# Prologue rework: the transposed activations copied out of PSUM by two engines, earlier vector transposes, and reordered norm and modulation steps

A Trainium2 kernel in raw Bass, reviewed for correctness before it was run.

## The reference

~~~python
import math
import jax, jax.numpy as jnp
from jax import lax
import numpy as np
D_MODEL = 1024
BATCH = 1
SEQ = 512
DEPTH = 2
DEC_BATCH = 8
DEC_SEQ = 8
PAST_LEN = 4096
PAGE_SIZE = 128
D_MIX = D_MODEL
D_HALF = D_MIX // 2
LRU_HEADS = 8
LRU_HEAD_DIM = D_HALF // LRU_HEADS
LRU_CONV = 4
RG_C = 8.0
SC_CONV = 3
FFN_CONV = 3
D_FF = 2816
N_IN = 5 * D_HALF
EPS = 1e-6
kernel_name = "hybrid_rglru_shortconv_convffn_step"
def rmsnorm(x, g):
    xf = x.astype(jnp.float32)
    y = xf * lax.rsqrt(jnp.mean(xf * xf, axis=-1, keepdims=True) + EPS)
    return (y * g.astype(jnp.float32)).astype(x.dtype)
def causal_conv(x, buf, w):
    K = w.shape[0]
    T = x.shape[1]
    xp = jnp.concatenate([buf.astype(x.dtype), x], axis=1)
    y = xp[:, 0:T] * w[0]
    for k in range(1, K):
        y = y + xp[:, k:k + T] * w[k]
    return y, xp[:, T:]
def block_diag(x, w, b):
    B_, T_, _ = x.shape
    xh = x.reshape(B_, T_, LRU_HEADS, LRU_HEAD_DIM)
    y = jnp.einsum('bthi,hij->bthj', xh, w).reshape(B_, T_, D_HALF)
    return y + b
def rglru(x, r, i, lam, h0):
    xf = x.astype(jnp.float32)
    rf = r.astype(jnp.float32)
    if_ = i.astype(jnp.float32)
    log_a = -RG_C * rf * jax.nn.softplus(-lam.astype(jnp.float32))
    a = jnp.exp(log_a)
    mult = jnp.sqrt(-jnp.expm1(2.0 * log_a))
    b = mult * (if_ * xf)
    b = b.at[:, 0].add(a[:, 0] * h0.astype(jnp.float32))
    def comb(left, right):
        a1, b1 = left
        a2, b2 = right
        return a1 * a2, a2 * b1 + b2
    _, h = lax.associative_scan(comb, (a, b), axis=1)
    return h.astype(x.dtype), h[:, -1].astype(h0.dtype)
def layer(x, c, st_h, st_lc, st_sc, st_fc,
          w_ada, b_ada, norm1_g, norm2_g, w_in, lru_conv_w, lru_conv_b,
          lru_wa, lru_ba, lru_wx, lru_bx, lru_lambda, sc_conv_w, w_out,
          ffn_w_up, ffn_conv_w, ffn_w_down):
    mod = (jax.nn.silu(c) @ w_ada + b_ada)[:, None, :]
    sh1, sc1, g1, sh2, sc2, g2 = jnp.split(mod, 6, axis=-1)
    hn = rmsnorm(x, norm1_g) * (1.0 + sc1) + sh1
    proj = hn @ w_in
    xl, gl, bs, cs, hs = jnp.split(proj, 5, axis=-1)
    xc, new_lc = causal_conv(xl, st_lc, lru_conv_w)
    xc = xc + lru_conv_b
    r = jax.nn.sigmoid(block_diag(xc, lru_wa, lru_ba))
    ig = jax.nn.sigmoid(block_diag(xc, lru_wx, lru_bx))
    h_seq, h_last = rglru(xc, r, ig, lru_lambda, st_h)
    lru_out = h_seq * jax.nn.gelu(gl)
    zc, new_sc = causal_conv(cs * hs, st_sc, sc_conv_w)
    sc_out = bs * zc
    mix = jnp.concatenate([lru_out, sc_out], axis=-1) @ w_out
    x = x + g1 * mix
    hn2 = rmsnorm(x, norm2_g) * (1.0 + sc2) + sh2
    u, v = jnp.split(hn2 @ ffn_w_up, 2, axis=-1)
    uc, new_fc = causal_conv(u, st_fc, ffn_conv_w)
    x = x + g2 * ((jax.nn.gelu(uc) * v) @ ffn_w_down)
    return x, h_last, new_lc, new_sc, new_fc
def run_trunk(x, c, st_h, st_lc, st_sc, st_fc, w_ada, b_ada, norm1_g, norm2_g,
              w_in, lru_conv_w, lru_conv_b, lru_wa, lru_ba, lru_wx, lru_bx,
              lru_lambda, sc_conv_w, w_out, ffn_w_up, ffn_conv_w, ffn_w_down,
              final_g):
    hs, lcs, scs, fcs = [], [], [], []
    for l in range(DEPTH):
        x, h, lc, sc, fc = layer(
            x, c, st_h[l], st_lc[l], st_sc[l], st_fc[l],
            w_ada[l], b_ada[l], norm1_g[l], norm2_g[l], w_in[l], lru_conv_w[l],
            lru_conv_b[l], lru_wa[l], lru_ba[l], lru_wx[l], lru_bx[l],
            lru_lambda[l], sc_conv_w[l], w_out[l], ffn_w_up[l], ffn_conv_w[l],
            ffn_w_down[l])
        hs.append(h); lcs.append(lc); scs.append(sc); fcs.append(fc)
    y = rmsnorm(x, final_g)
    return y, jnp.stack(hs), jnp.stack(lcs), jnp.stack(scs), jnp.stack(fcs)
def setup_inputs(seed: int = 0) -> dict:
    key = jax.random.key(seed)
    ks = iter(jax.random.split(key, 40))
    nrm = lambda shape, s: jax.random.normal(next(ks), shape, jnp.float32) * s
    d = {}
    d["x_prompt"] = nrm((BATCH, SEQ, D_MODEL), 1.0)
    d["x_sample"] = nrm((DEC_BATCH, DEC_SEQ, D_MODEL), 1.0)
    d["c_prompt"] = nrm((BATCH, D_MODEL), 1.0)
    d["c_sample"] = nrm((DEC_BATCH, D_MODEL), 1.0)
    d["state_lru_h"] = nrm((DEPTH, DEC_BATCH, D_HALF), 0.5)
    d["state_lru_conv"] = nrm((DEPTH, DEC_BATCH, LRU_CONV - 1, D_HALF), 0.5)
    d["state_sc_conv"] = nrm((DEPTH, DEC_BATCH, SC_CONV - 1, D_HALF), 0.5)
    d["state_ffn_conv"] = nrm((DEPTH, DEC_BATCH, FFN_CONV - 1, D_FF), 0.5)
    d["w_ada"] = nrm((DEPTH, D_MODEL, 6 * D_MODEL), 0.5 * D_MODEL ** -0.5)
    d["b_ada"] = nrm((DEPTH, 6 * D_MODEL), 0.01)
    d["norm1_g"] = 1.0 + nrm((DEPTH, D_MODEL), 0.01)
    d["norm2_g"] = 1.0 + nrm((DEPTH, D_MODEL), 0.01)
    d["w_in"] = nrm((DEPTH, D_MODEL, N_IN), D_MODEL ** -0.5)
    d["lru_conv_w"] = nrm((DEPTH, LRU_CONV, D_HALF), LRU_CONV ** -0.5)
    d["lru_conv_b"] = nrm((DEPTH, D_HALF), 0.01)
    d["lru_wa"] = nrm((DEPTH, LRU_HEADS, LRU_HEAD_DIM, LRU_HEAD_DIM), LRU_HEAD_DIM ** -0.5)
    d["lru_ba"] = nrm((DEPTH, D_HALF), 0.01)
    d["lru_wx"] = nrm((DEPTH, LRU_HEADS, LRU_HEAD_DIM, LRU_HEAD_DIM), LRU_HEAD_DIM ** -0.5)
    d["lru_bx"] = nrm((DEPTH, D_HALF), 0.01)
    u = jax.random.uniform(next(ks), (DEPTH, D_HALF), jnp.float32, 0.9, 0.999)
    a0 = u ** (1.0 / RG_C)
    d["lru_lambda"] = jnp.log(a0) - jnp.log1p(-a0)
    d["sc_conv_w"] = nrm((DEPTH, SC_CONV, D_HALF), SC_CONV ** -0.5)
    d["w_out"] = nrm((DEPTH, D_MIX, D_MODEL), D_MIX ** -0.5)
    d["ffn_w_up"] = nrm((DEPTH, D_MODEL, 2 * D_FF), D_MODEL ** -0.5)
    d["ffn_conv_w"] = nrm((DEPTH, FFN_CONV, D_FF), FFN_CONV ** -0.5)
    d["ffn_w_down"] = nrm((DEPTH, D_FF, D_MODEL), D_FF ** -0.5)
    d["final_g"] = 1.0 + nrm((D_MODEL,), 0.01)
    return d
def reference(x_prompt, x_sample, c_prompt, c_sample, state_lru_h, state_lru_conv,
              state_sc_conv, state_ffn_conv, w_ada, b_ada, norm1_g, norm2_g, w_in,
              lru_conv_w, lru_conv_b, lru_wa, lru_ba, lru_wx, lru_bx, lru_lambda,
              sc_conv_w, w_out, ffn_w_up, ffn_conv_w, ffn_w_down, final_g):
    dt = x_prompt.dtype
    p_h = jnp.zeros((DEPTH, BATCH, D_HALF), dt)
    p_lc = jnp.zeros((DEPTH, BATCH, LRU_CONV - 1, D_HALF), dt)
    p_sc = jnp.zeros((DEPTH, BATCH, SC_CONV - 1, D_HALF), dt)
    p_fc = jnp.zeros((DEPTH, BATCH, FFN_CONV - 1, D_FF), dt)
    y_prompt, nh_p, nlc_p, nsc_p, nfc_p = run_trunk(
        x_prompt, c_prompt, p_h, p_lc, p_sc, p_fc, w_ada, b_ada, norm1_g, norm2_g,
        w_in, lru_conv_w, lru_conv_b, lru_wa, lru_ba, lru_wx, lru_bx, lru_lambda,
        sc_conv_w, w_out, ffn_w_up, ffn_conv_w, ffn_w_down, final_g)
    y_sample, nh_s, nlc_s, nsc_s, nfc_s = run_trunk(
        x_sample, c_sample, state_lru_h, state_lru_conv, state_sc_conv,
        state_ffn_conv, w_ada, b_ada, norm1_g, norm2_g, w_in, lru_conv_w,
        lru_conv_b, lru_wa, lru_ba, lru_wx, lru_bx, lru_lambda, sc_conv_w, w_out,
        ffn_w_up, ffn_conv_w, ffn_w_down, final_g)
    return (y_prompt, y_sample, nh_p, nlc_p, nsc_p, nfc_p, nh_s, nlc_s, nsc_s, nfc_s)
_drawn_inputs = setup_inputs
def setup_inputs(seed=0):
    import zlib
    import numpy as np
    out = dict(_drawn_inputs(seed))
    spreads = {}
    factors = {'norm1_g': 3.772,
     'norm2_g': 26.719,
     'lru_ba': 43.319,
     'lru_bx': 30.467,
     'final_g': 31.062,
     'lru_conv_b': 4.554}
    for name, (base, spread) in spreads.items():
        noise = np.random.default_rng([zlib.crc32(name.encode()), seed]).standard_normal(out[name].shape)
        drawn = base * np.exp(spread * noise) if base else spread * noise
        out[name] = __import__('jax').numpy.asarray(drawn.astype(out[name].dtype))
    for name, factor in factors.items():
        out[name] = (out[name] * factor).astype(out[name].dtype)
    return out
~~~

## The kernel before

This version passed the check below.

Parts that the change does not touch are left out, as marked.

~~~python
from contextlib import ExitStack
import concourse.bass as bass
from concourse import mybir
F32 = mybir.dt.float32
F32R = mybir.dt.float32r
ALU = mybir.AluOpType
ACT = mybir.ActivationFunctionType
P = 128
EPS = 1e-6
RG_C = 8.0
def hybrid_trunk_kernel(nc, a, o):
    L, D = a["w_ada"].shape[:2]
    SEQ = a["x_prompt"].shape[1]
    NB, TS = a["x_sample"].shape[:2]
    DH = a["lru_lambda"].shape[1]
    DFF = a["ffn_conv_w"].shape[2]
    HD = a["lru_wa"].shape[2]
    KX, KH, KF = D // P, DH // P, DFF // P
    HALF = (SEQ + NB * TS) // 2
    HP, HB = SEQ // 2, NB // 2
    HS = HALF - HP
    TOK = 2 * HALF
    PADS = 3
    SB0, SW = PADS + SEQ, PADS + TS
    PADW = SB0 + NB * SW
    NJ = 1 + NB
    GROUPS = [8, 8, KF - 16]
    NST_ = NB * TS
    assert (KX, KH, KF, HALF, NJ) == (8, 4, 22, 288, 9)
    V_BADA, V_N1, V_N2, V_CW, V_CB, V_BA, V_BX, V_LAM, V_SW = 0, 48, 56, 64, 80, 84, 88, 92, 96
    V_FW, V_SH, V_SLC, V_SSC, V_SF, V_SP, V_NSP, VN = 108, 174, 206, 302, 366, 718, 722, 726
    VT = [(0, 108, 4, 0), (1, 98, 4, 108), (2, 96, 4, 206), (3, 64, 4, 302),
          (4, 128, 5, 0), (5, 128, 5, 128), (6, 96, 5, 256)]
    N_LCS, N_SCS, N_HS, N_LCP, N_SCP, N_HP, N_FP, N_FS, NN = 0, 96, 160, 192, 204, 212, 216, 260, 612
    NST = [(0, 96), (96, 96), (192, 68), (260, 128), (388, 128), (516, 96)]
    NSO = [("lru_conv_s", 0, 0, 96, 0), ("sc_conv_s", 1, 0, 64, 0), ("lru_h_s", 1, 64, 32, 0),
# ... lines 37 to 39 left out
    T_CS, T_HS, T_BS, T_GL, T_WOUT = 4, 8, 12, 16, 20
    T_UP, T_DN = [28, 52, 76], [44, 68, 88]
    TL, PL = 96, 48
    MOD_SH1, MOD_G1, MOD_SH2, MOD_SC2, MOD_G2 = 0, 16, 24, 32, 40
    MOD_SC1 = 8
    with ExitStack() as ctx:
        def sb(name, shape, dt=F32):
            return ctx.enter_context(nc.sbuf_tensor(name, shape, dt))
        def sem(name):
            return ctx.enter_context(nc.semaphore(name))
        X = sb("X", [P, KX, 2, HALF])
        NH = sb("norm_hi", [P, KX, 2, HALF], F32R)
        NL = sb("norm_lo", [P, KX, 2, HALF], F32R)
        MH = sb("mid_hi", [P, 8, 2, HALF], F32R)
        ML = sb("mid_lo", [P, 8, 2, HALF], F32R)
        RAW = sb("w_raw", [P, 2, 8, 256])
        WH = sb("w_hi", [P, 2, 8, 256], F32R)
        WL = sb("w_lo", [P, 2, 8, 256], F32R)
        AW = sb("ada_w", [P, 2048])
        CT = sb("silu_c", [P, KX, 32])
        VEC = sb("vec", [P, L, VN])
        CUR = sb("vec_now", [P, VN])
        MOD = sb("mod", [P, 6 * KX, NJ])
        GS = sb("gain", [P, KX, NJ])
        BNEXT = sb("bias_next", [P, 16])
        ADS = sb("ada_rows", [P, 512])
        BLK = sb("gate_w", [P, 2, KH, P])
        IDN = sb("ident", [P, P])
        ONE = sb("ones", [P, P])
        AVG = sb("avg", [P, 1])
        EPST = sb("eps", [P, 1])
        STD = sb("std", [P, 6])
        RST = sb("rstd", [P, 6])
        NS = sb("new_states", [P, NN])
        SMALL = sb("small", [P, 160])
        XTMP = sb("x_tmp", [P, 2, NST_])
        WORK = sb("work", [P, 15 * PADW])
        def wk(i):
            return WORK[:, i * PADW:(i + 1) * PADW]
        CIN = [wk(0), wk(1)]
        XC = [wk(2 + c) for c in range(KH)]
        Z = [wk(6 + c) for c in range(KH)]
        TR, TI, TT = wk(10), wk(11), wk(12)
        HID = [wk(13), wk(14)]
        UC, GE = [wk(2), wk(3)], [wk(4), wk(5)]
        ACC = wk(14)[:, 0:TOK]
        SQ = [wk(11)[:, 0:TOK], wk(12)[:, 0:TOK]]
        SQ0 = [NS[:, 0:TOK], CUR[:, 0:TOK]]
        RSS = wk(4)[:, 0:TOK]
        T1 = [wk(3)[:, 0:TOK], wk(5)[:, 0:TOK]]
        DIAG = WORK[:, 13 * PADW:13 * PADW + 6 * P].rearrange("p (i n) -> p i n", i=6)
        NSR = WORK[:, 7 * PADW:7 * PADW + 6 * P].rearrange("p (i n) -> p i n", i=6)
        FGB = WORK[:, 0:D]
        XROW = WORK[:, 0:6 * D].rearrange("p (a n) -> p a n", a=6)
        VROW = WORK[:, 6 * D:6 * D + 15 * P].rearrange("p (a n) -> p a n", a=15)
        RAWF = [RAW[:, i].rearrange("p k n -> p (k n)") for i in range(2)]
        EARLY = [(AW[:], None), (RAWF[0], None), (RAWF[1], None), (WORK[:, 0:2048], None), (WORK[:, 2048:4096], None),
                 (WORK[:, 4096:6144], None), (AW[:], 0), (WORK[:, 0:2048], 3)]
        YROW = [RAW[:, i // 2].rearrange("p k n -> p (k n)")[:, (i % 2) * D:(i % 2 + 1) * D] for i in range(4)] \
            + [AW[:, 0:D], AW[:, D:2 * D]]
        PS = ctx.enter_context(nc.psum_tensor("ps", [P, 8, 512], F32))
        B_R, B_I, B_MISC, B_ADA = 4, 5, 6, 7
        def halves(t):
            return t[:, 0:TOK].rearrange("p (h n) -> p h n", h=2)
        def pr(t3):
# ... lines 105 to 107 left out
        def pp(t):
            return t[:, PADS:SB0].rearrange("p (h n) -> p h n", h=2)
        def spad(t):
            return t[:, SB0:PADW].rearrange("p (b n) -> p b n", b=NB)
        def sp4(t):
            return t[:, SB0:PADW].rearrange("p (h b n) -> p h b n", h=2, b=HB)[:, :, :, PADS:SW]
        def slot(s):
            return PS[:, 2 * s:2 * s + 2, 0:HALF]
        def perseq(v):
# ... lines 117 to 123 left out
        ada_w_full, ada_slices = sem("ada_w_full"), sem("ada_slices")
        ada_rows_ready, ada_cols_done, mod_ready = sem("ada_rows_ready"), sem("ada_cols_done"), sem("mod_ready")
        blk_full, gate_done, gate_read, xc_ready = sem("blk_full"), sem("gate_done"), sem("gate_read"), sem("xc_ready")
        lru_act, m2_ready, scan_ready = sem("lru_act"), sem("m2_ready"), sem("scan_ready")
        conv_out, gelu_out = sem("conv_out"), sem("gelu_out")
        lru_prod, prod_hi, mid_ready = sem("lru_prod"), sem("prod_hi"), sem("mid_ready")
        norm_f, norm_hi, norm_ready = sem("norm_f"), sem("norm_hi_ready"), sem("norm_ready")
        x_ready, sq_ready, acc_ready = sem("x_ready"), sem("sq_ready"), sem("acc_ready")
        stat_done, std_ready, diag_ready, rs_done = sem("stat_done"), sem("std_ready"), sem("diag_ready"), sem("rs_done")
        ns_ready, ns_rows, ns_out, ns_stored = sem("ns_ready"), sem("ns_rows"), sem("ns_out"), sem("ns_stored")
        dve_step, act_step, pool_step = sem("dve_step"), sem("act_step"), sem("pool_step")
        c_in, x_in, ident_ready = sem("c_in"), sem("x_in"), sem("ident_ready")
        c_cols, c_sig, c_ready, v_cols, v_ready = sem("c_cols"), sem("c_sig"), sem("c_ready"), sem("v_cols"), sem("v_ready")
        x_cols, lam_e = sem("x_cols"), sem("lam_e")
        fg_in, y_cols, y_rows, y_out = sem("fg_in"), sem("y_cols"), sem("y_rows"), sem("y_out")
        early_full = [sem(f"early_full{k}") for k in range(KX)]
        v_in = [sem(f"v_in{l}") for l in range(L)]
        t1_ready, rs_copied, ns_read = sem("t1_ready"), sem("rs_copied"), sem("ns_read")
        NVEC = 16
        block = ctx.enter_context(nc.Block())
        def done(l, t):
            return l * TL + t + 5
        def read(l, t):
            return l * (TL // 2) + t // 2 + 2
        def vectors(engine, l):
# ... lines 149 to 151 left out
            for i, r, src in (
# ... lines 153 to 161 left out
                    (4, 0, fs[0:128]), (5, 0, fs[128:256]), (6, 0, fs[256:352])):
                engine.dma_start(VROW[r:r + src.shape[0], 7 * l + i, :], src).then_inc(v_in[l], 16)
        @block.sync
        def _(sp):
            for r, src in ((0, a["c_prompt"]), (8, a["c_sample"])):
                src = src.rearrange("b (k p) -> (b k) p", p=P)
                sp.dma_start(VROW[r:r + src.shape[0], 14, :], src).then_inc(c_in, 16)
            sp.dma_start(XROW[:, 0:4, :], a["x_prompt"][0].rearrange("(a p) n -> p a n", p=P)).then_inc(x_in, 16)
            xs = a["x_sample"].rearrange("b t n -> (b t) n")
# ... lines 171 to 173 left out
            for k, (dst, after) in enumerate(EARLY):
                if k == 3:
                    sp.wait_ge(x_cols, KX)
                if after is not None:
                    sp.wait_ge(ada_slices, after + 2)
                sp.dma_start(dst, ada0[k, :, 0:2048]).then_inc(early_full[k], 16)
            sp.wait_ge(ada_slices, 4)
            def load(p, s, src):
                src = src.rearrange("o (k p) c -> p (o k) c", p=P)
# ... lines 183 to 217 left out
        def _(pool):
            pool.sem_inc(ns_stored, 1)
            nc.gpsimd.memset(IDN[:], 0.0).then_inc(pool_step, 1)
            pool.wait_ge(pool_step, 1)
            nc.gpsimd.affine_select(out=IDN[:], in_=IDN[:], compare_op=ALU.not_equal, fill=1.0, base=0,
# ... lines 223 to 229 left out
            def ada_load(n, l, r, k):
                chunk = l * KX + k
                pool.wait_ge(ada_slices, n + 1)
                pool.dma_start(AW[:], a["w_ada"].rearrange("l (k p) c -> (l k) p c", p=P)
                               [bass.ds(chunk, 1), :, r * 2048:(r + 1) * 2048]
# ... lines 235 to 255 left out
        def _(pe):
            T = nc.tensor
# ... lines 258 to 268 left out
            def tile(pair, i, xh, xl, order, ready=None):
# ... lines 270 to 272 left out
                for j, k in enumerate(order):
                    if ready is not None:
                        pe.wait_ge(ready[0], ready[1] + (j + 1))
                    last = chunk(i, i % 2, k, xh, xl, j == 0, j == len(order) - 1)
                last.then_inc(tile_done, 1)
            def first_quad(pair, ready, rs):
                half = KX // 2
                for k, tiles in [(k, range(4)) for k in range(half)] + \
# ... lines 281 to 283 left out
                    for i in tiles:
# ... lines 285 to 292 left out
                        if k == KX - 1:
                            last.then_inc(tile_done, 1)
            def ada_slice(n, k):
                src = EARLY[k][0] if n is None else AW
# ... lines 297 to 300 left out
                for g in range(4):
                    last = T.matmul(PS[32 * g:32 * g + 32, B_ADA, :], CT[:, k, :], src[:, g * 512:(g + 1) * 512],
                                    start=(k == 0), stop=(k == KX - 1))
                last.then_inc(ada_slices, 1)
            def ada_turn(m):
                pe.wait_ge(ada_rows_ready, m)
                for q in range(4):
                    last = T.transpose(PS[:, B_MISC, q * P:(q + 1) * P], ADS[:, q * P:(q + 1) * P], IDN[:])
                last.then_inc(ada_cols_done, 1)
            def norm_stats(m):
                pe.wait_ge(acc_ready, m)
                for i, h, t0, w in token_tiles():
                    last = T.matmul(PS[0:w, B_ADA, i:i + 1], ACC[:, h * HALF + t0:h * HALF + t0 + w], AVG[:],
                                    start=True, stop=True)
                last.then_inc(stat_done, 1)
            def norm_spread(m):
                pe.wait_ge(diag_ready, m)
                for i, h, t0, w in token_tiles():
                    last = T.matmul(PS[:, 6 + h, t0:t0 + w], ONE[0:w, :], DIAG[0:w, i, 0:w], start=True, stop=True)
                last.then_inc(rs_done, 1)
            pe.wait_ge(ident_ready, 4)
            pe.wait_ge(c_in, 32)
            T.transpose(PS[:, B_MISC, 0:72], VROW[0:72, 14, :], IDN[0:72, 0:72]).then_inc(c_cols, 1)
            pe.wait_ge(x_in, 48)
            for k in range(KX):
                if k >= 2:
                    pe.wait_ge(x_ready, k - 1)
                for i, h, t0, w in token_tiles():
                    last = T.transpose(PS[:, 2 * (k % 2) + h, t0:t0 + w], XROW[0:w, i, k * P:(k + 1) * P], IDN[0:w, 0:w])
                last.then_inc(x_cols, 1)
            norm_stats(1)
            pe.wait_ge(c_ready, 1)
            pe.wait_ge(std_ready, 1)
            for k in range(KX):
                ada_slice(None, k)
                if k == 2:
                    for l in range(L):
                        pe.wait_ge(v_in[l], 16 * NVEC)
                        if l:
                            pe.wait_ge(v_ready, 2 * l)
                        for i, n, b, c in VT:
                            last = T.transpose(PS[:, b, c:c + n], VROW[0:n, 7 * l + i, :], IDN[0:n, 0:n])
                        last.then_inc(v_cols, 1)
            ada_turn(1)
            with pe.Fori(0, L) as l:
                pe.wait_ge(mod_ready, l * 3 + 1)
                norm_spread(l * 2 + 1)
                first_quad(l * PL, l * 16, l * 2 + 1)
                for t in range(4, T_UP[0]):
                    if t < T_WOUT:
                        tile(l * PL + t // 4 * 2, t % 4, NH, NL, range(KX))
                    else:
                        tile(l * PL + t // 4 * 2, t % 4, MH, ML, [4, 5, 6, 7, 0, 1, 2, 3],
                             (mid_ready, l * 30) if t == T_WOUT else None)
                    if t in (12, 20):
                        if t == 12:
# ... lines 357 to 364 left out
                    if t in (9, 11, 13, 15):
# ... lines 366 to 373 left out
                        for m, b in ((0, B_R), (1, B_I)):
                            T.matmul(PS[:, b, :], BLK[:, m, c, :], XC[c][:, PADS:SB0], start=True, stop=True)
                            T.matmul(PS[:, B_MISC, m * NST_:(m + 1) * NST_], BLK[:, m, c, :],
                                     spad(XC[c])[:, :, PADS:SW], start=True, stop=True).then_inc(gate_done, 1)
                pe.wait_ge(ada_rows_ready, l * 3 + 4)
                norm_stats(l * 2 + 2)
# ... lines 380 to 383 left out
                for g, K in enumerate(GROUPS):
# ... lines 385 to 393 left out
                    if g == 2:
                        pe.wait_ge(ns_ready, l + 1)
                        pe.wait_ge(mod_ready, l * 3 + 4)
                        for i, (c0, n) in enumerate(NST):
                            last = T.transpose(PS[0:n, B_MISC if i < 4 else B_R, (i % 4) * P:(i % 4 + 1) * P],
                                               NS[:, c0:c0 + n], IDN[:])
                        last.then_inc(ns_rows, 1)
                        for i in range(4):
                            tile(l * PL + T_DN[g] // 2 + 2, i, MH, ML, range(K))
# ... lines 403 to 405 left out
            for i, h, t0, w in token_tiles():
# ... lines 407 to 409 left out
                for k in range(KX):
                    last = T.transpose(PS[0:w, 2 * s + k // 4, (k % 4) * P:(k % 4 + 1) * P], X[:, k, h, t0:t0 + w], IDN[:])
                last.then_inc(y_cols, 1)
        @block.scalar
        def _(act):
            A = nc.scalar.activation
            vectors(act, 0)
            def split(l, n, q=0):
                s = n % 2
                act.wait_ge(raw_full[s], l * (8 * PL) + q * 16 + 16 * (n // 2 + 1))
                act.wait_ge(tile_done, l * TL + q * 4 + (2 * n + 2))
                A(WH[:, s], RAW[:, s], ACT.Copy).then_inc(hi_done, 1)
            def ada_rows(m, first=False):
                act.wait_ge(ada_slices, m * 8 + 1)
                if not first:
                    act.wait_ge(ada_cols_done, m - 1)
                A(ADS[:], PS[:, B_ADA, :], ACT.Copy).then_inc(ada_rows_ready, 1)
            def std(m):
                act.wait_ge(stat_done, m)
                A(STD[:, 0:4], PS[:, B_ADA, 0:4], ACT.Sqrt, bias=EPST[:])
                A(STD[0:HS, 4:6], PS[0:HS, B_ADA, 4:6], ACT.Sqrt, bias=EPST[0:HS, :]).then_inc(std_ready, 1)
            def square(n, m, sq=SQ):
                act.wait_ge(x_ready, n + (m + 1))
                A(halves(sq[m % 2]), X[:, m], ACT.Square).then_inc(sq_ready, 1)
            def norm_round(m, n, sh):
                for k in range(KX):
                    act.wait_ge(t1_ready, n + (k + 1))
                    if k == 1:
                        A(halves(RSS), PS[:, 6:8, 0:HALF], ACT.Copy).then_inc(rs_copied, 1)
                    A(pr(NH[:, k]), pr(halves(T1[k % 2])), ACT.Identity, scale=GS[:, k, 0:1], bias=MOD[:, sh + k, 0:1])
                    act.wait_ge(norm_f, n + (k + 1))
                    A(NH[:, k, :, HP:HALF], halves(HID[k % 2])[:, :, HP:HALF], ACT.Copy).then_inc(norm_hi, 1)
            act.wait_ge(c_cols, 1)
            A(SMALL[:, 0:72], PS[:, B_MISC, 0:72], ACT.Sigmoid).then_inc(c_sig, 1)
            act.preload_act_table(ACT.Sqrt)
            for k in range(KX):
                square(0, k, SQ0)
            std(1)
            for l in range(L):
                act.wait_ge(v_cols, l + 1)
                A(VEC[:, l, 0:366], PS[:, 4, 0:366], ACT.Copy).then_inc(v_ready, 1)
                A(VEC[:, l, 366:718], PS[:, 5, 0:352], ACT.Copy).then_inc(v_ready, 1)
            act.wait_ge(v_ready, 2 * L)
            for l in range(L):
                A(SMALL[:, 80 + 4 * l:84 + 4 * l], VEC[:, l, V_LAM:V_LAM + 4], ACT.Abs).then_inc(act_step, 1)
            act.wait_ge(act_step, L)
            A(SMALL[:, 88:96], SMALL[:, 80:88], ACT.Exp, scale=-1.0).then_inc(lam_e, 1)
            split(0, 0)
            ada_rows(1, first=True)
            with act.Fori(0, L) as l:
                split(l, 1)
                norm_round(l * 2 + 1, l * 16, MOD_SH1)
                for c in range(KH):
                    act.wait_ge(tile_done, done(l, c))
                    if c >= 2:
                        act.wait_ge(xc_ready, l * 4 + (c - 1))
                    A(pp(CIN[c % 2]), pr(slot(c)), ACT.Copy)
                    A(sp4(CIN[c % 2]), sm(slot(c)), ACT.Copy).then_inc(psum_free[c % 2], 1)
                    if c == 1:
                        split(l, 2)
                split(l, 3)
                act.wait_ge(ns_stored, l + 1)
                for c in range(KH):
                    act.wait_ge(tile_done, done(l, T_CS + c))
                    A(pp(Z[c]), pr(slot(c % 2)), ACT.Copy)
                    A(sp4(Z[c]), sm(slot(c % 2)), ACT.Copy).then_inc(psum_free[c % 2], 1)
                    if c == 1:
                        split(l, 4)
                split(l, 5)
                def gates(c):
# ... lines 480 to 488 left out
                    A(TT[:, PADS:], TR[:, PADS:], ACT.Tanh, scale=CUR[:, V_SP + c:V_SP + c + 1])
                    A(TR[:, PADS:], TR[:, PADS:], ACT.Exp, scale=CUR[:, V_NSP + c:V_NSP + c + 1]).then_inc(lru_act, 1)
                    act.wait_ge(m2_ready, l * 4 + (c + 1))
                    A(TT[:, PADS:], TT[:, PADS:], ACT.Sqrt).then_inc(lru_act, 1)
                def sc_round(c):
                    act.wait_ge(psum_free[c % 2], read(l, T_BS + c))
                    A(MH[:, 4 + c], halves(HID[c % 2]), ACT.Copy).then_inc(prod_hi, 1)
                gates(0)
                split(l, 6)
# ... lines 498 to 508 left out
                for c in range(KH):
                    act.wait_ge(tile_done, done(l, T_GL + c))
                    if c >= 2:
                        act.wait_ge(lru_prod, l * 4 + (c - 1))
                    A(CIN[c % 2][:, PADS:PADS + TOK].rearrange("p (h n) -> p h n", h=2), slot(c % 2),
                      ACT.Gelu_apprx_tanh).then_inc(psum_free[c % 2], 1)
                    if c == 1:
                        split(l, 10)
                    act.wait_ge(lru_prod, l * 4 + (c + 1))
                    A(MH[:, c], halves(HID[c % 2]), ACT.Copy).then_inc(prod_hi, 1)
                ada_rows(l * 3 + 3)
                split(l, 11)
                act.preload_act_table(ACT.Sqrt)
                for m in range(KX):
                    if m == 7:
                        ada_rows(l * 3 + 4)
                    square(l * 16 + 8, m)
                    if m in (1, 3, 5):
                        split(l, 12 + m // 2)
                std(l * 2 + 2)
                split(l, T_UP[0] // 2 + 1)
                act.preload_act_table(ACT.Gelu_apprx_tanh)
                norm_round(l * 2 + 2, l * 16 + 8, MOD_SH2)
                def up_quad(g, q, made, v_slot):
                    if v_slot == 0:
                        split(l, T_UP[g] // 2 + 1, q)
                    for e in range(2):
                        act.wait_ge(tile_done, l * TL + q * 4 + (T_UP[g] + e + 5))
                        A(pp(CIN[e]), pr(slot(e)), ACT.Copy)
                        A(sp4(CIN[e]), sm(slot(e)), ACT.Copy).then_inc(psum_free[e], 1)
                    split(l, T_UP[g] // 2 + 2, q)
                    for e in range(2):
                        act.wait_ge(conv_out, l * KF + q * 2 + (made + e + 1))
                        A(GE[e][:, PADS:], UC[e][:, PADS:], ACT.Gelu_apprx_tanh).then_inc(gelu_out, 1)
                    for e in range(2):
                        act.wait_ge(psum_free[e], l * PL + q * 2 + (T_UP[g] // 2 + 3))
# ... lines 545 to 547 left out
                for g, K in enumerate(GROUPS):
                    if g:
                        act.preload_act_table(ACT.Gelu_apprx_tanh)
                    else:
                        up_quad(0, 0, 0, 2)
                    with act.Fori(1 if g == 0 else 0, K // 2) as q:
                        up_quad(g, q, made, 0)
                    nd = T_DN[g] // 2
                    split(l, nd + 1)
                    if g < 2:
                        for n in range(nd + 2, nd + 5):
                            split(l, n)
                    else:
                        act.preload_act_table(ACT.Sqrt)
                        for m in range(KX):
                            square(l * 16 + 16, m)
                            if m in (1, 3):
                                split(l, nd + 2 + m // 2)
                            if m == 5:
                                split(l, PL)
                            if m == 4:
                                act.wait_ge(ns_rows, l + 1)
                                for i, (c0, n) in enumerate(NST):
                                    A(NSR[0:n, i, :], PS[0:n, B_MISC if i < 4 else B_R, (i % 4) * P:(i % 4 + 1) * P],
                                      ACT.Copy).then_inc(ns_read, 1)
                        std(l * 2 + 3)
                    made += K
        @block.vector
        def _(dve):
            V = nc.vector
            class Steps:
                base, n = 0, 0
                def __call__(self, ins):
                    ins.then_inc(dve_step, 1)
                    self.n += 1
                    dve.wait_ge(dve_step, self.base + self.n)
            step = Steps()
            dve.sem_inc(lo_done, 2)
# ... lines 586 to 591 left out
            def low(dst_lo, src, hi, signal):
                V.tensor_tensor(dst_lo, src, hi.bitcast(F32), ALU.subtract).then_inc(signal, 1)
            def product(row, g2, g4, src, signal):
                V.tensor_tensor(pr(halves(row)), g2, pr(src), ALU.mult)
                V.tensor_tensor(sm(halves(row)), g4, sm(src), ALU.mult).then_inc(signal, 1)
            def modulation(m, c0, bias):
                dve.wait_ge(ada_cols_done, m)
                out = MOD[:, c0:c0 + 16, :].rearrange("p (g q) j -> p g q j", g=4)
# ... lines 600 to 602 left out
            def gains(c0, v):
                step(V.tensor_scalar(GS[:], MOD[:, c0:c0 + KX, :], 1.0, None, ALU.add))
                g = CUR[:, v:v + KX].rearrange("p (k u) -> p k u", u=1).broadcast_to([P, KX, NJ])
                step(V.tensor_tensor(GS[:], GS[:], g, ALU.mult))
            def sum_square(n, m, sq=SQ):
                dve.wait_ge(sq_ready, n + (m + 1))
                if m == 0:
                    ins = V.tensor_copy(ACC, sq[0])
# ... lines 611 to 614 left out
                else:
                    ins.then_inc(acc_ready, 1)
            def rstd(m):
                dve.wait_ge(std_ready, m)
                step(V.reciprocal(RST[:], STD[:]))
            def diag(m):
# ... lines 621 to 623 left out
            def normalise(m, n, sh):
                def scaled(k):
                    rs = PS[:, 6:8, 0:HALF] if k < 2 else halves(RSS)
                    V.tensor_tensor(halves(T1[k % 2]), X[:, k], rs, ALU.mult).then_inc(t1_ready, 1)
                    dve.wait_ge(t1_ready, n + (k + 1))
                dve.wait_ge(rs_done, m)
# ... lines 630 to 641 left out
            def residual(wait, s, xm, mod, free, signal=None):
# ... lines 643 to 645 left out
                tmp = XTMP[:, s].rearrange("p (h b t) -> p h b t", h=2, t=TS)
                V.tensor_tensor(tmp, sm(slot(s)), perseq(mod(1, NJ)), ALU.mult).then_inc(psum_free[s], 1)
                dve.wait_ge(psum_free[s], free)
                ins = V.tensor_tensor(sm(xm), sm(xm), tmp, ALU.add)
                if signal is None:
                    step(ins)
                else:
                    ins.then_inc(signal, 1)
            def conv3(out, row, w):
                step(V.tensor_scalar(out[:, PADS:], row[:, PADS:], w(2), None, ALU.mult))
                for k in range(2):
                    ins = V.scalar_tensor_tensor(out=out[:, PADS:], in0=row[:, k + 1:PADW - 2 + k], scalar=w(k),
                                                 in1=out[:, PADS:], op0=ALU.mult, op1=ALU.add)
                    if k == 0:
                        step(ins)
                return ins
            step(V.memset(CT[:], 0.0))
            step(V.memset(STD[:], 1.0))
            dve.wait_ge(c_sig, 1)
            step(V.tensor_tensor(CT[:, :, 0], PS[:, B_MISC, 0:8], SMALL[:, 0:8], ALU.mult))
            (V.tensor_tensor(CT[:, :, 1:NJ], PS[:, B_MISC, 8:72].rearrange("p (b k) -> p k b", k=KX),
                                 SMALL[:, 8:72].rearrange("p (b k) -> p k b", k=KX), ALU.mult)).then_inc(c_ready, 1)
            for k in range(KX):
                dve.wait_ge(x_cols, k + 1)
                V.tensor_copy(X[:, k], slot(k % 2)).then_inc(x_ready, 1)
                if k:
                    sum_square(0, k - 1, SQ0)
            sum_square(0, KX - 1, SQ0)
            dve.wait_ge(lam_e, 1)
            E, Zs, Z2, Q, M0 = (SMALL[:, c:c + 8] for c in (88, 96, 104, 112, 120))
            step(V.tensor_scalar(Q, E, 2.0, None, ALU.add))
            step(V.reciprocal(Q, Q))
            step(V.tensor_tensor(Zs, E, Q, ALU.mult))
            step(V.tensor_tensor(Z2, Zs, Zs, ALU.mult))
            step(V.tensor_scalar(Q, Z2, 1.0 / 17, None, ALU.mult))
            for d in (15, 13, 11, 9, 7, 5, 3):
                step(V.scalar_tensor_tensor(out=Q, in0=Q, scalar=1.0 / d, in1=Z2, op0=ALU.add, op1=ALU.mult))
            step(V.scalar_tensor_tensor(out=Q, in0=Q, scalar=1.0, in1=Zs, op0=ALU.add, op1=ALU.mult))
            for l in range(L):
                m0, q0 = M0[:, 4 * l:4 * l + 4], Q[:, 4 * l:4 * l + 4]
                step(V.tensor_scalar(m0, VEC[:, l, V_LAM:V_LAM + 4], -1.0, 0.0, ALU.mult, ALU.max))
                step(V.scalar_tensor_tensor(out=m0, in0=q0, scalar=2.0, in1=m0, op0=ALU.mult, op1=ALU.add))
                step(V.tensor_scalar(VEC[:, l, V_SP:V_SP + 4], m0, RG_C, None, ALU.mult))
                step(V.tensor_scalar(VEC[:, l, V_NSP:V_NSP + 4], m0, -RG_C, None, ALU.mult))
            split(0, 0)
            modulation(1, MOD_SH1, VEC[:, 0, 0:16])
            dve.wait_ge(ada_slices, KX + 1)
            for row in CIN + [TR, TI]:
                step(V.memset(row[:, 0:PADS], 0.0))
            for row in Z + [TR, TI]:
                step(V.memset(spad(row)[:, :, 0:PADS], 0.0))
            step(V.tensor_copy(CUR[:], VEC[:, 0, :]))
            dve.wait_ge(mod_ready, 1)
            gains(MOD_SC1, V_N1)
            before = step.n
            with dve.Fori(0, L) as l:
                step.base, step.n = l * DVE_STEPS + before, 0
                after = l * -1 + (L - 1)
                rstd(l * 2 + 1)
                diag(l * 2 + 1)
                split(l, 1)
                normalise(l * 2 + 1, l * 16, MOD_SH1)
                slc = CUR[:, V_SLC:V_SLC + 96].rearrange("p (b k c) -> p b k c", k=3, c=KH)
                nlcs = NS[:, N_LCS:N_LCS + 96].rearrange("p (b k c) -> p b k c", k=3, c=KH)
                nlcp = NS[:, N_LCP:N_LCP + 12].rearrange("p (k c) -> p k c", c=KH)
                for c in range(KH):
                    row, s = CIN[c % 2], c % 2
                    step(V.tensor_copy(spad(row)[:, :, 0:3], slc[:, :, :, c]))
                    dve.wait_ge(psum_free[s], read(l, c))
                    V.tensor_copy(nlcp[:, :, c], row[:, SB0 - 3:SB0])
                    V.tensor_copy(nlcs[:, :, :, c], spad(row)[:, :, SW - 3:SW])
                    cw = [CUR[:, V_CW + 4 * k + c:V_CW + 4 * k + c + 1] for k in range(4)]
                    out = XC[c][:, PADS:]
                    step(V.tensor_scalar(out, row[:, PADS:], cw[3], CUR[:, V_CB + c:V_CB + c + 1], ALU.mult, ALU.add))
# ... lines 720 to 735 left out
                def c_times_h(c):
# ... lines 737 to 739 left out
                    V.tensor_tensor(pp(Z[c]), pp(Z[c]), pr(slot(s)), ALU.mult)
                    V.tensor_tensor(sp4(Z[c]), sp4(Z[c]), sm(slot(s)), ALU.mult).then_inc(psum_free[s], 1)
                    dve.wait_ge(psum_free[s], read(l, T_HS + c))
                    V.tensor_copy(NS[:, N_SCP:N_SCP + 8].rearrange("p (k c) -> p k c", c=KH)[:, :, c], Z[c][:, SB0 - 2:SB0])
# ... lines 744 to 764 left out
                def short_conv(c):
                    s = c % 2
                    step(conv3(CIN[0], Z[c], lambda k: CUR[:, V_SW + 4 * k + c:V_SW + 4 * k + c + 1]))
                    dve.wait_ge(tile_done, done(l, T_BS + c))
                    product(HID[s], pp(CIN[0]), sp4(CIN[0]), slot(s), psum_free[s])
                    dve.wait_ge(prod_hi, l * 30 + (c + 1))
                    low(ML[:, 4 + c], halves(HID[s]), MH[:, 4 + c], mid_ready)
                c_times_h(0)
                c_times_h(1)
                lru_m2(0)
                c_times_h(2)
                lru_scan(0)
                split(l, 6)
                c_times_h(3)
                lru_m2(1)
                lru_scan(1)
                split(l, 7)
                short_conv(0)
                modulation(l * 3 + 2, 16, CUR[:, 16:32])
                short_conv(1)
                split(l, 8)
                lru_m2(2)
                short_conv(2)
                lru_scan(2)
                short_conv(3)
                split(l, 9)
                lru_m2(3)
                lru_scan(3)
                for c in range(KH):
                    s = c % 2
                    dve.wait_ge(psum_free[s], read(l, T_GL + c))
                    gl = CIN[s][:, PADS:PADS + TOK].rearrange("p (h n) -> p h n", h=2)
                    product(HID[s], pp(XC[c]), sp4(XC[c]), gl, lru_prod)
                    if c == 1:
# ... lines 799 to 844 left out
                for g, K in enumerate(GROUPS):
# ... lines 846 to 872 left out
                    else:
                        V.tensor_copy(XTMP[:, 0, 0:1], NS[:, 0:1]).then_inc(ns_ready, 1)
                        dve.wait_ge(ns_ready, l + 1)
                        split(l, nd + 1)
                        step(V.tensor_copy(CUR[:], VEC[:, bass.ds(after, 1), :].rearrange("p o n -> p (o n)")))
                        dve.wait_ge(mod_ready, l * 3 + 4)
                        gains(MOD_SC1, V_N1)
                        for m in range(KX):
                            residual(done(l, T_DN[g] + m), m % 2, X[:, m], lambda a_, b_, m=m: MOD[:, MOD_G2 + m, a_:b_],
                                     read(l, T_DN[g] + m), x_ready)
                            if m:
                                sum_square(l * 16 + 16, m - 1)
                            if m in (1, 3):
                                split(l, nd + 2 + m // 2)
                            if m == 5:
                                split(l, PL)
                        sum_square(l * 16 + 16, KX - 1)
                    made += K
                assert step.n == DVE_STEPS, step.n
            step.base, step.n = L * DVE_STEPS + before, 0
            dve.wait_ge(std_ready, 2 * L + 1)
            step(V.reciprocal(RST[:], STD[:]))
            dve.wait_ge(fg_in, 16)
            for i, h, t0, w in token_tiles():
                s = i % 3
                dve.wait_ge(y_cols, i + 1)
                V.scalar_tensor_tensor(out=YROW[i][0:w].rearrange("p (b n) -> p b n", b=2), in0=PS[0:w, 2 * s:2 * s + 2, :],
                                       scalar=RST[0:w, i:i + 1], in1=FGB[0:w].rearrange("p (b n) -> p b n", b=2),
                                       op0=ALU.mult, op1=ALU.mult).then_inc(y_rows, 1)
UP_STEPS = 6
DVE_STEPS = 180
_OUT = ["y_prompt", "y_sample", "new_lru_h_p", "new_lru_conv_p", "new_sc_conv_p", "new_ffn_conv_p",
        "new_lru_h_s", "new_lru_conv_s", "new_sc_conv_s", "new_ffn_conv_s"]
_INS = ["x_prompt", "x_sample", "c_prompt", "c_sample", "state_lru_h", "state_lru_conv", "state_sc_conv",
# ... lines 907 to 909 left out
def kernel(**inputs):
# ... lines 911 to 915 left out
    for name in _INS:
        arrays["in_" + name] = x = np.ascontiguousarray(inputs[name])
        a[name] = nc.dram_tensor("in_" + name, x.shape, mybir.dt.from_np(x.dtype), kind="ExternalInput").ap()
    L, DB, _, DH = inputs["state_lru_conv"].shape
    DFF = inputs["state_ffn_conv"].shape[3]
# ... lines 921 to 923 left out
    for name, shape in zip(_OUT, shapes):
        o[name] = nc.dram_tensor("out_" + name, tuple(shape), F32, kind="ExternalOutput").ap()
# ... lines 926 to 929 left out
~~~

## The change

The change shortens the start of the kernel. The copies of the eight transposed X chunks out of PSUM are split between the Vector engine (even chunks) and the Scalar engine (odd chunks, signalled by the new `x_copied`). The parameter transposes of both layers move ahead of the first norm statistics, into separate banks so that they need not wait for each other. Reciprocals, pad memsets, the first weight split and one modulation step also move, so that each engine does the work others wait on as early as it can.

~~~diff
--- before.py
+++ after.py
@@ -134,8 +134,9 @@
         dve_step, act_step, pool_step = sem("dve_step"), sem("act_step"), sem("pool_step")
         c_in, x_in, ident_ready = sem("c_in"), sem("x_in"), sem("ident_ready")
         c_cols, c_sig, c_ready, v_cols, v_ready = sem("c_cols"), sem("c_sig"), sem("c_ready"), sem("v_cols"), sem("v_ready")
         x_cols, lam_e = sem("x_cols"), sem("lam_e")
+        x_copied = sem("x_copied")
         fg_in, y_cols, y_rows, y_out = sem("fg_in"), sem("y_cols"), sem("y_rows"), sem("y_out")
         early_full = [sem(f"early_full{k}") for k in range(KX)]
         v_in = [sem(f"v_in{l}") for l in range(L)]
         t1_ready, rs_copied, ns_read = sem("t1_ready"), sem("rs_copied"), sem("ns_read")
@@ -323,25 +324,24 @@
             T.transpose(PS[:, B_MISC, 0:72], VROW[0:72, 14, :], IDN[0:72, 0:72]).then_inc(c_cols, 1)
             pe.wait_ge(x_in, 48)
             for k in range(KX):
                 if k >= 2:
-                    pe.wait_ge(x_ready, k - 1)
+                    pe.wait_ge(x_copied if k % 2 else x_ready, k // 2)
                 for i, h, t0, w in token_tiles():
                     last = T.transpose(PS[:, 2 * (k % 2) + h, t0:t0 + w], XROW[0:w, i, k * P:(k + 1) * P], IDN[0:w, 0:w])
                 last.then_inc(x_cols, 1)
+            for l in range(L):
+                pe.wait_ge(v_in[l], 16 * NVEC)
+                if l:
+                    pe.wait_ge(x_ready, KX // 2)
+                for i, n, b, c in VT:
+                    last = T.transpose(PS[:, b - 4 * l, c:c + n], VROW[0:n, 7 * l + i, :], IDN[0:n, 0:n])
+                last.then_inc(v_cols, 1)
             norm_stats(1)
             pe.wait_ge(c_ready, 1)
             pe.wait_ge(std_ready, 1)
             for k in range(KX):
                 ada_slice(None, k)
-                if k == 2:
-                    for l in range(L):
-                        pe.wait_ge(v_in[l], 16 * NVEC)
-                        if l:
-                            pe.wait_ge(v_ready, 2 * l)
-                        for i, n, b, c in VT:
-                            last = T.transpose(PS[:, b, c:c + n], VROW[0:n, 7 * l + i, :], IDN[0:n, 0:n])
-                        last.then_inc(v_cols, 1)
             ada_turn(1)
             with pe.Fori(0, L) as l:
                 pe.wait_ge(mod_ready, l * 3 + 1)
                 norm_spread(l * 2 + 1)
@@ -427,11 +427,11 @@
             def std(m):
                 act.wait_ge(stat_done, m)
                 A(STD[:, 0:4], PS[:, B_ADA, 0:4], ACT.Sqrt, bias=EPST[:])
                 A(STD[0:HS, 4:6], PS[0:HS, B_ADA, 4:6], ACT.Sqrt, bias=EPST[0:HS, :]).then_inc(std_ready, 1)
-            def square(n, m, sq=SQ):
+            def square(n, m):
                 act.wait_ge(x_ready, n + (m + 1))
-                A(halves(sq[m % 2]), X[:, m], ACT.Square).then_inc(sq_ready, 1)
+                A(halves(SQ[m % 2]), X[:, m], ACT.Square).then_inc(sq_ready, 1)
             def norm_round(m, n, sh):
                 for k in range(KX):
                     act.wait_ge(t1_ready, n + (k + 1))
                     if k == 1:
@@ -442,21 +442,30 @@
             act.wait_ge(c_cols, 1)
             A(SMALL[:, 0:72], PS[:, B_MISC, 0:72], ACT.Sigmoid).then_inc(c_sig, 1)
             act.preload_act_table(ACT.Sqrt)
             for k in range(KX):
-                square(0, k, SQ0)
+                if k % 2:
+                    act.wait_ge(x_cols, k + 1)
+                    A(X[:, k], slot(1), ACT.Copy).then_inc(x_copied, 1)
+                    act.wait_ge(x_copied, k // 2 + 1)
+                else:
+                    act.wait_ge(x_ready, k // 2 + 1)
+                if k >= 2:
+                    act.wait_ge(dve_step, k + 1)
+                A(halves(SQ0[k % 2]), X[:, k], ACT.Square).then_inc(sq_ready, 1)
             std(1)
             for l in range(L):
                 act.wait_ge(v_cols, l + 1)
-                A(VEC[:, l, 0:366], PS[:, 4, 0:366], ACT.Copy).then_inc(v_ready, 1)
-                A(VEC[:, l, 366:718], PS[:, 5, 0:352], ACT.Copy).then_inc(v_ready, 1)
+                A(VEC[:, l, 0:366], PS[:, 4 - 4 * l, 0:366], ACT.Copy).then_inc(v_ready, 1)
+                A(VEC[:, l, 366:718], PS[:, 5 - 4 * l, 0:352], ACT.Copy).then_inc(v_ready, 1)
             act.wait_ge(v_ready, 2 * L)
             for l in range(L):
                 A(SMALL[:, 80 + 4 * l:84 + 4 * l], VEC[:, l, V_LAM:V_LAM + 4], ACT.Abs).then_inc(act_step, 1)
             act.wait_ge(act_step, L)
             A(SMALL[:, 88:96], SMALL[:, 80:88], ACT.Exp, scale=-1.0).then_inc(lam_e, 1)
+            act.preload_act_table(ACT.Sqrt)
+            ada_rows(1, first=True)
             split(0, 0)
-            ada_rows(1, first=True)
             with act.Fori(0, L) as l:
                 split(l, 1)
                 norm_round(l * 2 + 1, l * 16, MOD_SH1)
                 for c in range(KH):
@@ -521,9 +530,9 @@
                 act.preload_act_table(ACT.Sqrt)
                 for m in range(KX):
                     if m == 7:
                         ada_rows(l * 3 + 4)
-                    square(l * 16 + 8, m)
+                    square(l * 16 + 4, m)
                     if m in (1, 3, 5):
                         split(l, 12 + m // 2)
                 std(l * 2 + 2)
                 split(l, T_UP[0] // 2 + 1)
@@ -559,9 +568,9 @@
                             split(l, n)
                     else:
                         act.preload_act_table(ACT.Sqrt)
                         for m in range(KX):
-                            square(l * 16 + 16, m)
+                            square(l * 16 + 12, m)
                             if m in (1, 3):
                                 split(l, nd + 2 + m // 2)
                             if m == 5:
                                 split(l, PL)
@@ -665,10 +674,11 @@
             step(V.tensor_tensor(CT[:, :, 0], PS[:, B_MISC, 0:8], SMALL[:, 0:8], ALU.mult))
             (V.tensor_tensor(CT[:, :, 1:NJ], PS[:, B_MISC, 8:72].rearrange("p (b k) -> p k b", k=KX),
                                  SMALL[:, 8:72].rearrange("p (b k) -> p k b", k=KX), ALU.mult)).then_inc(c_ready, 1)
             for k in range(KX):
-                dve.wait_ge(x_cols, k + 1)
-                V.tensor_copy(X[:, k], slot(k % 2)).then_inc(x_ready, 1)
+                if k % 2 == 0:
+                    dve.wait_ge(x_cols, k + 1)
+                    V.tensor_copy(X[:, k], slot(0)).then_inc(x_ready, 1)
                 if k:
                     sum_square(0, k - 1, SQ0)
             sum_square(0, KX - 1, SQ0)
             dve.wait_ge(lam_e, 1)
@@ -686,23 +696,26 @@
                 step(V.tensor_scalar(m0, VEC[:, l, V_LAM:V_LAM + 4], -1.0, 0.0, ALU.mult, ALU.max))
                 step(V.scalar_tensor_tensor(out=m0, in0=q0, scalar=2.0, in1=m0, op0=ALU.mult, op1=ALU.add))
                 step(V.tensor_scalar(VEC[:, l, V_SP:V_SP + 4], m0, RG_C, None, ALU.mult))
                 step(V.tensor_scalar(VEC[:, l, V_NSP:V_NSP + 4], m0, -RG_C, None, ALU.mult))
-            split(0, 0)
+            rstd(1)
             modulation(1, MOD_SH1, VEC[:, 0, 0:16])
-            dve.wait_ge(ada_slices, KX + 1)
-            for row in CIN + [TR, TI]:
-                step(V.memset(row[:, 0:PADS], 0.0))
-            for row in Z + [TR, TI]:
-                step(V.memset(spad(row)[:, :, 0:PADS], 0.0))
             step(V.tensor_copy(CUR[:], VEC[:, 0, :]))
             dve.wait_ge(mod_ready, 1)
             gains(MOD_SC1, V_N1)
+            dve.wait_ge(ada_slices, KX + 1)
+            for row in Z:
+                V.memset(spad(row)[:, :, 0:PADS], 0.0)
+            for row in (TR, TI):
+                V.memset(row[:, 0:PADS], 0.0)
+                V.memset(spad(row)[:, :, 0:PADS], 0.0)
+            V.memset(CIN[0][:, 0:PADS], 0.0)
+            step(V.memset(CIN[1][:, 0:PADS], 0.0))
+            split(0, 0)
             before = step.n
             with dve.Fori(0, L) as l:
                 step.base, step.n = l * DVE_STEPS + before, 0
                 after = l * -1 + (L - 1)
-                rstd(l * 2 + 1)
                 diag(l * 2 + 1)
                 split(l, 1)
                 normalise(l * 2 + 1, l * 16, MOD_SH1)
                 slc = CUR[:, V_SLC:V_SLC + 96].rearrange("p (b k c) -> p b k c", k=3, c=KH)
@@ -777,11 +790,11 @@
                 split(l, 6)
                 c_times_h(3)
                 lru_m2(1)
                 lru_scan(1)
+                modulation(l * 3 + 2, 16, CUR[:, 16:32])
                 split(l, 7)
                 short_conv(0)
-                modulation(l * 3 + 2, 16, CUR[:, 16:32])
                 short_conv(1)
                 split(l, 8)
                 lru_m2(2)
                 short_conv(2)
@@ -886,13 +899,12 @@
                                 split(l, nd + 2 + m // 2)
                             if m == 5:
                                 split(l, PL)
                         sum_square(l * 16 + 16, KX - 1)
+                        rstd(l * 2 + 3)
                     made += K
                 assert step.n == DVE_STEPS, step.n
             step.base, step.n = L * DVE_STEPS + before, 0
-            dve.wait_ge(std_ready, 2 * L + 1)
-            step(V.reciprocal(RST[:], STD[:]))
             dve.wait_ge(fg_in, 16)
             for i, h, t0, w in token_tiles():
                 s = i % 3
                 dve.wait_ge(y_cols, i + 1)
~~~

## The check

The check is the build for the chip, then a run in the instruction-level simulator with its race detector on. The run must end, and the outputs must be finite and agree with the reference within bounds. The ways it can end:

A. it passes
B. a data race: two accesses to the same memory (SBUF, PSUM or DRAM) that nothing orders, a PSUM bank conflict among them
C. a semaphore race: a wait that different increments can meet, or an increment or clear that is not ordered with a wait and can change what the wait sees
D. deadlock or hang: instructions wait on each other for ever, whether the build finds the cycle, the simulator stops, or the run times out
E. NaN or inf turns up in an output or on the way
F. wrong values: finite, but they differ from the reference by more than the check allows
G. a read of memory that was never written or still holds another tile's data, or an access out of bounds
H. the build refuses the kernel: no space, an operand or instruction that the hardware rules do not allow, or a check of the builder such as low-precision accumulation
I. the chip stops the program with an error

## The review, before the run

**`x_ready` counts.** The prologue now gives 4 increments instead of 8, and each layer still gives 16. `square(l * 16 + 4, m)` and `square(l * 16 + 12, m)` match. `sq_ready` still gets 8 in the prologue, so the `sum_square` bases hold.

**Slots 0 and 1.** For k=2, PE waits `x_ready` 1 (X0 out of banks 0–1). For k=3 it waits `x_copied` 1 (X1 out of banks 2–3), and so on. This is correct.

**Vector transposes.** Layer 0 uses banks 4 and 5, which are free. Layer 1 uses banks 0 and 1 after `x_ready` 4, when X6 is out. ACT reads `4 - 4 * l` and `5 - 4 * l`, which matches. `first_quad` reuses banks 0 and 1 only after `mod_ready`. DVE raises that after `lam_e`, which ACT raises after waiting for `v_ready` 2L. Safe.

**rstd.** It ran once at each loop start and once after the loop. It now runs once before the loop and once at each loop end, with `std_ready` values 1, 3, 5. The per-trip step count stays 180.

**Memsets.** They still follow `ada_slices` 9 and touch disjoint columns. Only the last is stepped, but DVE finishes in order, as `product` already assumes.

**In-loop modulation.** DVE now waits for `ada_cols_done` before `short_conv(0)`. This is safe if ACT's `ada_rows(l*3+2)` precedes `sc_round(0)`. That line is not shown, but PE's turn near tile 12 needs it early. Small deadlock risk.

**SQ0 reuse (least trusted).** `SQ0` has two buffers, `NS[:, 0:TOK]` and `CUR[:, 0:TOK]`. ACT's square k overwrites the buffer that DVE's `sum_square(0, k - 2, SQ0)` reads.

In the old code `x_ready` k+1 covered this. DVE copied X[k] only after `sum_square(k-2)` had passed its step wait. Odd chunks no longer go through DVE, so the new guard is `act.wait_ge(dve_step, k + 1)`.

Counting `dve_step`:
- memset of `CT` is 1, memset of `STD` is 2 and the `CT[:, :, 0]` product is 3.
- The second `CT` product signals `c_ready`, not a step.
- `sum_square(0)` is therefore step 4, and `sum_square(m)` is step m+4.
- Square k needs `sum_square(k-2)`, which is step k+2. The wait asks for k+1.

Even k is rescued by `act.wait_ge(x_ready, k // 2 + 1)`: DVE copies X[k] after `sum_square(k-2)` has completed.

Odd k has no such cover. At k=3 ACT holds:
- `dve_step` 4, which means `sum_square(0)` is done.
- `x_ready` 2, which means the X2 copy is done. `sum_square(1)` comes after that copy.
- `x_cols` 4, for which PE waited only on `x_copied` 1 and `x_ready` 1.

None of these proves that `sum_square(1)`, step 5, has finished reading `CUR`. ACT's square of X3 then writes `CUR`. The same hole exists at k=5 (waits 6, needs 7) and k=7 (waits 8, needs 9).

In time the accesses probably do not overlap. After the X2 copy, DVE runs one add over 576 elements, while ACT runs a square and a PSUM copy before the second square. So the numbers may well come out right. A detector that judges by what the waits guarantee still reports a write after read with no order. One that credits the semaphore's current value might miss it.

**Other hazards.** `CUR` is rewritten from `VEC` only after `lam_e`, which follows `acc_ready` through `std(1)`. `X` odd chunks reach DVE through `sq_ready`, raised after ACT's own `x_copied` wait. `dve_step` and `x_copied` each have a single incrementing engine, so no wait is ambiguous. Dtypes and shapes of the new ACT copy agree: `[P, 2, HALF]` on both sides.

Chances: A 0.14, B 0.77, C 0.02, D 0.04, E 0.005, F 0.01, G 0.005, H 0.005, I 0.005.

Forecast: B

## The result

The version failed with a data race.

~~~text
RaceCondition: Single-core race (core 0)
WRITE(vec_now) without proper synchronization with prior op READ(vec_now) which is DVE instruction #8, but this WRITE is only synchronized with DVE instructions through #7.
Prior Instruction I-5209 : DVE TensorTensor wait:S[sq_ready]>=2 out=[dt.float32@work_set+8442:[[9045, 128], [1, 576]]] in=[dt.float32@work_set+8442:[[9045, 128], [1, 576]], dt.float32@vec_now_set:[[726, 128], [1, 576]]] op=AluOpType.add  update:S[dve_step]++1
Current Instruction I-4388 : ACT Activation wait:S[dve_step]>=4 out=[dt.float32@vec_now_set:[[726, 128], [1, 576]]] in=[dt.float32@X_set+1728:[[4608, 128], [1, 576]], 0, 1, 0] func=ActivationFunctionType.Square  update:S[sq_ready]++1
~~~

## The repair

A later version passed the same check. Against the failing version:

~~~diff
--- before.py
+++ after.py
@@ -444,19 +444,19 @@
             act.preload_act_table(ACT.Sqrt)
             for k in range(KX):
                 if k % 2:
                     act.wait_ge(x_cols, k + 1)
                     A(X[:, k], slot(1), ACT.Copy).then_inc(x_copied, 1)
                     act.wait_ge(x_copied, k // 2 + 1)
                 else:
                     act.wait_ge(x_ready, k // 2 + 1)
                 if k >= 2:
-                    act.wait_ge(dve_step, k + 1)
+                    act.wait_ge(dve_step, k + 2)
                 A(halves(SQ0[k % 2]), X[:, k], ACT.Square).then_inc(sq_ready, 1)
             std(1)
             for l in range(L):
                 act.wait_ge(v_cols, l + 1)
                 A(VEC[:, l, 0:366], PS[:, 4 - 4 * l, 0:366], ACT.Copy).then_inc(v_ready, 1)
                 A(VEC[:, l, 366:718], PS[:, 5 - 4 * l, 0:352], ACT.Copy).then_inc(v_ready, 1)
             act.wait_ge(v_ready, 2 * L)
             for l in range(L):
                 A(SMALL[:, 80 + 4 * l:84 + 4 * l], VEC[:, l, V_LAM:V_LAM + 4], ACT.Abs).then_inc(act_step, 1)
~~~

## Why

**The fault.** ACT squares chunk k into `SQ0[k % 2]`, and DVE reads that buffer in `sum_square(0, k)`. Square k therefore overwrites what `sum_square(0, k - 2, SQ0)` reads. `SQ0` is `[NS[:, 0:TOK], CUR[:, 0:TOK]]`, and `CUR` is the tensor `vec_now` of the message.

In the version before, DVE copied every chunk and raised `x_ready`. DVE copied X[k] only after it had passed the step of `sum_square(k - 2)`. ACT's wait for `x_ready` k+1 therefore also covered the buffer. The change moves the odd chunks to ACT. For those, the new `act.wait_ge(dve_step, k + 1)` has to order the buffer.

**The count.** The memsets of `CT` and `STD` and the product into `CT[:, :, 0]` are steps 1 to 3. The second `CT` product signals `c_ready` instead. Then `sum_square(0)` is step 4 and `sum_square(1)` is step 5. The lines that attach the step are left out, but the message shows `update:S[dve_step]++1` on the DVE add. Square k needs step k+2, and the code asks for k+1.

**The message.** `X_set+1728` is 3 × 576, so the ACT instruction is the square of chunk 3, and its wait is `S[dve_step]>=4`. The reader waits for `S[sq_ready]>=2`, which makes it `sum_square(1)`.

The visible DVE compute instructions run:
- two memsets, #1 and #2
- two `CT` products, #3 and #4
- copy of X0, #5
- `sum_square(0)`, #6
- copy of X2, #7
- `sum_square(1)`, #8

Step 4 orders ACT after #6. ACT's earlier wait at k=2, `x_ready` 2, orders it after #7. Nothing orders it after #8, which is what the checker says.

The wait of k+1 added nothing at any k. At even k the wait on `x_ready` already implies step k+2. At odd k the previous trip's wait on `x_ready` already implies step k+1. The same gap exists by arithmetic at k=5 and k=7; the run stopped at the first report, so those were not run to a report.

**The repair.** Its single line, `act.wait_ge(dve_step, k + 2)`, makes squares 3, 5 and 7 wait for steps 5, 7 and 9, which are `sum_square(1)`, `(3)` and `(5)`. At even k the new value asks for what `x_ready` already gave. It is a cure, since the wait now names the completion of the very instruction that reads the buffer.

It adds no cycle: `sum_square(k - 2)` needs square k−2 and, for odd k, the copy of X[k−1], and both come before ACT's square k. The rest of the change stays as it was, and the later version passed. The bank moves, the lowered bases `l * 16 + 4` and `l * 16 + 12`, the moved `rstd`, memsets and modulation are therefore not the cause.

**Not settled.** The run stopped at the race, so it does not show whether the sums would have been wrong.

## On a chip

Yes, it could: the Trainium skill's page "Trainium Architecture — The Big Picture" says that engines run in parallel, synchronise only through semaphores, and that unsynchronised access to the same memory is a real hazard. If DVE were late, its add would take squares of X3 in place of those of X1, which spoils the mean square and so the first norm. By the code ACT runs a square and a copy after its wait on `x_ready` 2 before it reaches the bad write, so the usual timing may hide it; no chip run is shown.

## The review in hindsight

The forecast and the place were right. The deciding step was to number the `dve_step` increments one by one and set them against the wait: "Square k needs `sum_square(k-2)`, which is step k+2. The wait asks for k+1." The review then asked what else ACT holds at k=3 and listed `x_ready` 2 and `x_cols` 4, finding that neither reaches past the copy of X2. That is the same limit the checker prints as #7 against #8.

It also separated the even trips, which `x_ready` saves, from the odd ones.

One small flaw: "`sum_square(m)` is step m+4" does not hold for the last one, which takes the `ins.then_inc(acc_ready, 1)` branch. No square of the prologue waits for it, so the result is unaffected.

## What to carry to other kernels

When work moves from one engine to another, list every ordering that the old signal carried by the way: here `x_ready` also told ACT that a scratch buffer had been read. For a pair of buffers used in turn by two engines, number the increments from the first one and check that the writer waits for the reader of two turns back, for even and odd turns separately. A wait that is one too low can look like a guard while adding nothing to the waits around it.
